# A change to a kernel

A Trainium2 kernel in Tile for eight cores. Each change is traced through the code before it is run; then its result is given, and at the end why.

## The inputs

From the reference program:

~~~python
D_MODEL = 1024
BATCH = 1
SEQ = 256
DEPTH = 2
GRID_W = 64
CTX_LEN = 256
N_MOD = 9
D_FF = 2816
N_BRANCH = 4
BRANCH_WIDTH = D_MODEL // 2
GLA_HEADS = 4
GLA_DV = BRANCH_WIDTH // GLA_HEADS
GLA_DK = GLA_DV // 2
GLA_RANK = 16
GLA_NORMALIZER = 16.0
GLA_CHUNK = 64
SGU_GROUPS = 4
SGU_GC = BRANCH_WIDTH // SGU_GROUPS
SGU_CHUNK = 128
FNET_GROUPS = 4
FNET_GC = BRANCH_WIDTH // FNET_GROUPS
CONV_TAPS = 3
EPS = 1e-6
IN_SIZES = (GLA_HEADS * GLA_DK, GLA_HEADS * GLA_DK, BRANCH_WIDTH, BRANCH_WIDTH, 2 * GLA_RANK,
            BRANCH_WIDTH, BRANCH_WIDTH, BRANCH_WIDTH, BRANCH_WIDTH, BRANCH_WIDTH, BRANCH_WIDTH)
COL_Q = GLA_HEADS * GLA_DK
COL_K = 2 * GLA_HEADS * GLA_DK
COL_V = COL_K + BRANCH_WIDTH
COL_R = COL_V + BRANCH_WIDTH
COL_A = COL_R + 2 * GLA_RANK
IN_WIDTH = COL_A + 6 * BRANCH_WIDTH
kernel_name = 'hybrid_gla_sgu_fnet_conv_dit_block'
_drawn_inputs = setup_float32
def setup_float32(seed: int = 0) -> dict:
    key = jax.random.key(0)
    ks = jax.random.split(key, 22)
    def nrm(k, shape, scale):
        return scale * jax.random.normal(k, shape, jnp.float32)
    return {
        'x': nrm(ks[0], (BATCH, SEQ, D_MODEL), 1.0),
        'c': nrm(ks[1], (BATCH, D_MODEL), 1.0),
        'ctx': nrm(ks[2], (BATCH, CTX_LEN, D_MODEL), 1.0),
        'c_ctx': nrm(ks[3], (D_MODEL,), 1.0),
        'w_ada': nrm(ks[4], (DEPTH, D_MODEL, N_MOD * D_MODEL), 0.5 * D_MODEL ** -0.5),
        'b_ada': nrm(ks[5], (DEPTH, N_MOD * D_MODEL), 0.02),
        'g_norm': 1.0 + nrm(ks[6], (DEPTH, 3, D_MODEL), 0.05),
        'w_ff1': nrm(ks[7], (DEPTH, 2, D_MODEL, D_FF), D_MODEL ** -0.5),
        'w_ff3': nrm(ks[8], (DEPTH, 2, D_MODEL, D_FF), D_MODEL ** -0.5),
        'w_ff2': nrm(ks[9], (DEPTH, 2, D_FF, D_MODEL), D_FF ** -0.5),
        'w_in': nrm(ks[10], (DEPTH, D_MODEL, IN_WIDTH), D_MODEL ** -0.5),
        'w_gla_a2': nrm(ks[11], (DEPTH, 2, GLA_RANK, GLA_HEADS * GLA_DK), GLA_RANK ** -0.5),
        'b_gla_a2': 2.0 + nrm(ks[12], (DEPTH, 2, GLA_HEADS * GLA_DK), 0.1),
        'g_gla_norm': 1.0 + nrm(ks[13], (DEPTH, GLA_HEADS, GLA_DV), 0.05),
        'w_sgu': nrm(ks[14], (DEPTH, SGU_GROUPS, SGU_CHUNK, SGU_CHUNK), 0.5 * SGU_CHUNK ** -0.5),
        'b_sgu': 1.0 + nrm(ks[15], (DEPTH, SGU_GROUPS, SGU_CHUNK), 0.1),
        'w_conv': nrm(ks[16], (DEPTH, CONV_TAPS, BRANCH_WIDTH), CONV_TAPS ** -0.5),
        'w_branch': nrm(ks[17], (DEPTH, N_BRANCH, BRANCH_WIDTH, D_MODEL), BRANCH_WIDTH ** -0.5),
        'w_gate': nrm(ks[18], (DEPTH, N_BRANCH, D_MODEL, D_MODEL), D_MODEL ** -0.5),
        'b_gate': nrm(ks[19], (DEPTH, N_BRANCH, D_MODEL), 0.02),
        'w_out': nrm(ks[20], (DEPTH, D_MODEL, D_MODEL), D_MODEL ** -0.5),
        'g_final': 1.0 + nrm(ks[21], (D_MODEL,), 0.05),
    }
def setup_float32(seed=0):
    import zlib
    import numpy as np
    out = dict(_drawn_inputs(seed))
    spreads = {}
    factors = {'b_gla_a2': 53.184, 'g_gla_norm': 7.203, 'b_gate': 8.0, 'w_gla_a2': 8.0, 'b_sgu': 2.702}
    for name, (base, spread) in spreads.items():
        noise = np.random.default_rng([zlib.crc32(name.encode()), seed]).standard_normal(out[name].shape)
        drawn = base * np.exp(spread * noise) if base else spread * noise
        out[name] = jnp.asarray(drawn.astype(out[name].dtype))
    for name, factor in factors.items():
        out[name] = (out[name] * factor).astype(out[name].dtype)
    return out
def setup_inputs():
    return {k: jnp.asarray(v).astype(jnp.bfloat16) for k, v in setup_float32(0).items()}
~~~

## The kernel

This version passes the check below. Parts that the changes do not touch are left out, as marked.

~~~python
import numpy as np
import ml_dtypes
import concourse.bass as bass
from concourse import mybir
BF = mybir.dt.bfloat16
F32 = mybir.dt.float32
ACT = mybir.ActivationFunctionType
ALU = mybir.AluOpType
GROUPS = [list(range(8))]
EPS = 1e-6
LEVELS = (64, 32, 16, 8, 4, 2, 1)
def input_shard_spec():
    eight = ("core_a", "core_b", "hbm")
    return {
        "x": (None, eight, None),
        "ctx": (None, eight, None),
        "w_ff1": (None, None, None, eight),
        "w_ff3": (None, None, None, eight),
        "w_ff2": (None, None, eight, None),
    }
def _constants():
    P = 128
    t = np.arange(P)
    S, T = t[:, None], t[None, :]
# ... lines 25 to 50 left out
        mb=np.concatenate(mb, axis=1),
        masks=np.concatenate(masks, axis=1),
    )
    offs, cols, o = {}, [], 0
    for k, v in parts.items():
        v = np.asarray(v, np.float32)
        offs[k] = (o, o + v.shape[1])
        o += v.shape[1]
        cols.append(v)
    table = np.concatenate(cols, axis=1).astype(ml_dtypes.bfloat16)
    cl = []
    for half in range(2):
        own = half * 128 + t
        other = (1 - half) * 128 + t
        sc = 1.0 / np.sqrt(256.0 * 128.0)
        blocks = []
        for f, sg in ((np.cos, 1.0), (np.sin, -1.0)):
            for src in (own, other):
                blocks.append(sg * sc * f(2 * np.pi * np.outer(src, own) / 256))
        cl.append(np.concatenate(blocks, axis=1))
    cl = np.stack(cl).astype(ml_dtypes.bfloat16)
    vec = np.zeros((2, P, 6), np.float32)
    fwd = (t < 64).astype(np.float32)
    for half in range(2):
        w = np.where(fwd > 0, half, 1 - half)
        vec[half, :, 0] = w
        vec[half, :, 1] = 1 - w
        vec[half, :, 2] = half
        vec[half, :, 3] = 1 - half
        vec[half, :, 4] = 1 - fwd
        vec[half, :, 5] = fwd
    return offs, table, cl, vec
class Plan:
    def __init__(self):
        self.clk = dict(pe=0.0, act=0.0, dve=0.0, pool=0.0)
        self.fin, self.acc, self.tags = {}, {}, {}
        self.coll = {}
        self.loads = []
        self.last = 0.0
    def alloc(self, t, tag, bufs):
        ring = self.tags.setdefault(tag, [])
        n = t.tensor.name
        self.fin[n] = self.acc[n] = 0.0
        if len(ring) >= bufs:
            old = min(ring, key=lambda o: self.acc[o])
            ring.remove(old)
            self.fin[n] = self.acc[n] = self.acc[old] + 0.15
        ring.append(n)
    def when(self, *aps):
        return max([self.fin.get(a.tensor.name, 0.0) for a in aps], default=0.0)
    def op(self, e, cost, outs, ins):
        t = max(self.clk[e], self.when(*outs) - 0.05 if e != "pe" else 0.0, self.when(*ins))
        for o in outs:
            t = max(t, self.fin.get(o.tensor.name, 0.0) if o.tensor.name not in self.wrote else 0.0)
        end = t + cost
        self.clk[e] = end
        vis = end + (0.2 if e == "pe" else 0.14)
        for o in outs:
            self.wrote.add(o.tensor.name)
            self.fin[o.tensor.name] = max(self.fin.get(o.tensor.name, 0.0), vis)
        for a in (*outs, *ins):
            self.acc[a.tensor.name] = max(self.acc.get(a.tensor.name, 0.0), vis)
        self.last = max(self.last, vis)
    wrote = set()
    def exchange(self, dst, src, stream, nbytes):
        t = max(self.when(src) + 0.45, self.coll.get(stream, 0.0) + 0.8)
        end = t + nbytes / 360e3 + 1.0
        self.coll[stream] = end
        self.acc[src.tensor.name] = max(self.acc.get(src.tensor.name, 0.0), end - 0.5)
        self.fin[dst.tensor.name] = self.acc[dst.tensor.name] = end
        self.last = max(self.last, end)
    def load(self, dst, nbytes, depth):
        t = max(self.loads[-1] if self.loads else 0.0, self.loads[-depth] + 2.0 if len(self.loads) >= depth else 0.0)
        end = max(t, self.when(dst) - 2.0) + nbytes / 330e3
        self.loads.append(end)
        self.fin[dst.tensor.name] = end + 2.2
class Modelled:
    def __init__(self, eng, name, plan):
        self.eng, self.name, self.plan = eng, name, plan
    def __getattr__(self, f):
        fn = getattr(self.eng, f)
        def call(*a, **k):
            aps = [v for v in (*a, *k.values()) if hasattr(v, "tensor")]
            outs = [aps[0]] + ([k["accum_out"]] if "accum_out" in k else [])
            ins = [v for v in aps if not any(v is o for o in outs)]
            n = aps[0].free_size()
            if self.name == "pe":
                cost = max(0.027, n * 0.00047 * (4 if aps[1].dtype == F32 else 1))
            elif self.name == "act":
                cost = 0.05 + n * 0.00096
            else:
                cost = 0.065 + n * 0.00104
            self.plan.op(self.name, cost, outs, ins)
            return fn(*a, **k)
        return call
class Tiles:
    def __init__(self, pool, plan, bufs):
        self.pool, self.plan, self.bufs = pool, plan, bufs
    def tile(self, shape, dtype, **k):
        t = self.pool.tile(shape, dtype, **k)
        self.plan.alloc(t, (id(self), k.get("tag") or k["name"]), k.get("bufs") or self.bufs)
        return t
def kernel(tc, ins, outs):
    nc = tc.nc
    plan = Plan()
    V0, A0, SP, PO = nc.vector, nc.scalar, nc.sync, nc.gpsimd
    V, A, PE = Modelled(V0, "dve", plan), Modelled(A0, "act", plan), Modelled(nc.tensor, "pe", plan)
    offs, table, cl_np, vec_np = _constants()
    tab_d = nc.inline_tensor(table, name="k_tab")
    cl_d = nc.inline_tensor(cl_np, name="k_cl")
    vec_d = nc.inline_tensor(vec_np, name="k_vec")
    from contextlib import ExitStack
    es = ExitStack()
    with es:
        cpool = Tiles(es.enter_context(tc.sbuf_pool(name="const", bufs=1)), plan, 1)
        wpool = Tiles(es.enter_context(tc.sbuf_pool(name="wts", bufs=1)), plan, 1)
        apool = Tiles(es.enter_context(tc.sbuf_pool(name="acts", bufs=1)), plan, 1)
        xpool = Tiles(es.enter_context(tc.sbuf_pool(name="xch", bufs=1)), plan, 1)
        ppool = Tiles(es.enter_context(tc.psum_pool(name="ps", bufs=8)), plan, 8)
        es.enter_context(tc.manual_schedule(engines={mybir.EngineType.PE}))
        def ps(shape, dt=F32):
            return ppool.tile(shape, dt, name="ps", tag="ps")
        def allgather(dst, src, stream):
            with tc.collective(replica_groups=GROUPS, shared_outs=[dst], sems=1, stream=stream) as cc:
                (recv,) = cc.sems
                inc = cc.remote_dma_broadcast_einops(dst, src, remote_sem=recv, repeat="R p f -> S p R f")
                cc.wait_inc(recv, inc, acquire=[dst])
            plan.exchange(dst, src, stream, dst.partition_size() * dst.free_size() * (4 if dst.dtype == F32 else 2))
        def alltoall(dst, src, stream):
            with tc.collective(replica_groups=GROUPS, shared_outs=[dst], sems=1, stream=stream) as cc:
                (recv,) = cc.sems
                inc = cc.remote_dma_broadcast_einops(dst, src, remote_sem=recv, rearrange="R p S f -> S p R f")
                cc.wait_inc(recv, inc, acquire=[dst])
            plan.exchange(dst, src, stream, dst.partition_size() * dst.free_size() * (4 if dst.dtype == F32 else 2))
        A0.preload_act_table_set("natural_log_exp_and_others")
        pid = SP.partition_id()
        grp = pid // 2
        half = pid % 2
        bp = pid // 4
        cq = pid % 4
        vpid = V0.partition_id()
        vhalf = vpid % 2
        flow = []
        IN_FLIGHT = 3
        def wload(out, in_, n, free=False):
            kk = out.shape[1]
            step = (kk + n - 1) // n
            for i in range(0, kk, step):
                j = min(kk, i + step)
                ins_ = SP.dma_start(out=out[:, i:j], in_=in_[:, i:j])
                if not free and len(flow) >= IN_FLIGHT:
                    tc.add_manual_dep(
                        ins_.ins, flow[-IN_FLIGHT].ins.name,
                        mybir.DependencyInfo(mybir.DependencyClass.Sync, mybir.DependencyReason.DATA),
                        reason="dma pacing",
                    )
                flow.append(ins_)
                p = out[:, i:j]
                plan.load(out, p.partition_size() * p.free_size() * 2, 99 if free else IN_FLIGHT)
        tab = cpool.tile([128, table.shape[1]], BF, name="tab")
        early = offs["cs"][0]
        def C(k):
            a, b = offs[k]
            return tab[:, a:b]
        crow = cpool.tile([16, 128], BF, name="crow")
        A0.dma_start(out=crow[0:8, :], in_=ins["c"][0, :].rearrange("(k p) -> k p", p=128))
        SP.dma_start(out=crow[8:16, :], in_=ins["c_ctx"].rearrange("(k p) -> k p", p=128))
        A0.dma_start(out=tab[:, :early], in_=tab_d[:, :early])
        xrow = []
        for s, nm in enumerate(("x", "ctx")):
            t = xpool.tile([32, 1024], BF, name="xrow", tag=f"snd{s}")
            A0.dma_start(out=t[:], in_=ins[nm][0])
            xrow.append(t)
        wada = {}
        def load_ada(l, part, n, free=False):
            w = (384, 768)[part]
            t = wada[l, part] = wpool.tile([128, 8, w], BF, name=f"wada{l}{part}", tag=f"wada{part}")
            off = pid * w + (0, 3072)[part]
            wload(t[:], ins["w_ada"][l, :, bass.ds(off, w)].rearrange("(k p) c -> p k c", p=128), n, free)
        load_ada(0, 0, 2, True)
        vra = cpool.tile([128, 128], BF, name="vra")
        A0.dma_start(out=vra[0:72, :], in_=ins["b_ada"][0].rearrange("(r p) -> r p", p=128))
        A0.dma_start(out=vra[72:120, :], in_=ins["g_norm"].rearrange("l n (k p) -> (l n k) p", p=128))
        vrb = cpool.tile([128, 128], BF, name="vrb")
        A0.dma_start(out=vrb[0:72, :], in_=ins["b_ada"][1].rearrange("(r p) -> r p", p=128))
        A0.dma_start(out=vrb[72:80, :], in_=ins["g_final"].rearrange("(k p) -> k p", p=128))
        ffw = {}
        def load_ffn(l, j, free=False):
            a = wpool.tile([128, 8, 352], BF, name="w1", tag="w1", bufs=2)
            b = wpool.tile([128, 8, 352], BF, name="w3", tag="w3", bufs=2)
            c = wpool.tile([128, 3, 1024], BF, name="w2", tag="w2", bufs=2)
            wload(a[:], ins["w_ff1"][l, j].rearrange("(k p) c -> p k c", p=128), 2, free)
            wload(b[:], ins["w_ff3"][l, j].rearrange("(k p) c -> p k c", p=128), 2, free)
            wload(c[:, 0:2, :], ins["w_ff2"][l, j, 0:256, :].rearrange("(k p) c -> p k c", p=128), 2)
            wload(c[0:96, 2:3, :], ins["w_ff2"][l, j, 256:352, :].rearrange("(k p) c -> p k c", p=96), 1)
            ffw[l, j] = (a, b, c)
        load_ffn(0, 0, True)
        vec = cpool.tile([128, 6], F32, name="vec")
        SP.dma_start(out=vec[:], in_=vec_d[bass.ds(half, 1)].rearrange("o p c -> (o p) c"))
        for l in range(2):
            for b in range(2):
                SP.dma_start(
                    out=vrb[80 + 4 * l + 2 * b : 82 + 4 * l + 2 * b, :],
                    in_=ins["b_gate"][l, bass.ds(bp * 2 + b, 1), bass.ds(cq * 256, 256)].rearrange("o (c p) -> (o c) p", p=128),
                )
            SP.dma_start(
                out=vrb[88 + 3 * l : 91 + 3 * l, :], in_=ins["w_conv"][l, :, bass.ds(grp * 128, 128)]
            )
            SP.dma_start(
                out=vrb[94 + l : 95 + l, :], in_=ins["g_gla_norm"][l, bass.ds(grp, 1), :]
            )
        load_ada(0, 1, 4)
        mxw, hold = {}, {}
        def load_mixer(l):
            d = {}
            win = ins["w_in"][l].rearrange("(k p) c -> p k c", p=128)
            d["wty"] = wpool.tile([128, 8, 512], BF, name="wty", tag="wty")
            off = pid * 512 + 512 + ((pid + 6) // 8) * 32
            wload(d["wty"][:], win[:, :, bass.ds(off, 512)], 4)
            d["wqk"] = wpool.tile([128, 8, 128], BF, name="wqk", tag="wqk")
            d["wa"] = wpool.tile([128, 8, 32], BF, name="wa", tag="wa")
            wload(d["wqk"][:, :, 0:64], win[:, :, bass.ds(grp * 64, 64)], 1)
            wload(d["wqk"][:, :, 64:128], win[:, :, bass.ds(grp * 64 + 256, 64)], 1)
            wload(d["wa"][:], win[:, :, 1536:1568], 1)
            if l == 1:
                d["wv"] = wpool.tile([128, 8, 128], BF, name="wv", tag="wv")
                wload(d["wv"][:], win[:, :, bass.ds(grp * 128 + 512, 128)], 1)
            else:
                wload(tab[:, early:].unsqueeze(1)[:, :, 0:1408], tab_d[:, early:early + 1408].rearrange("p (o c) -> p o c", o=1), 1)
                wload(tab[:, early:].unsqueeze(1)[:, :, 1408:2816], tab_d[:, early + 1408:early + 2816].rearrange("p (o c) -> p o c", o=1), 1)
                wload(tab[:, early:].unsqueeze(1)[:, :, 2816:], tab_d[:, early + 2816:].rearrange("p (o c) -> p o c", o=1), 1)
                cl = hold["cl"] = cpool.tile([128, 4, 128], BF, name="cl")
                SP.dma_start(out=cl[:], in_=cl_d[bass.ds(half, 1)].rearrange("o p (b c) -> (o p) b c", b=4))
            d["wa2"] = cpool.tile([128, 128], BF, name=f"wa2_{l}")
            PO.memset(d["wa2"][:], 0.0)
            d["ba2"] = cpool.tile([1, 2, 64], BF, name=f"ba2_{l}")
            for r in range(8):
                o = 32 * (r // 2) + 16 * (r % 2)
                SP.dma_start(
# ... lines 290 to 293 left out
            d["ws"] = cpool.tile([128, 128], BF, name=f"ws_{l}")
            SP.dma_start(out=d["ws"][:], in_=ins["w_sgu"][l, bass.ds(grp, 1)].rearrange("o i j -> (o i) j"))
            d["bs"] = cpool.tile([1, 128], BF, name=f"bs_{l}")
            SP.dma_start(out=d["bs"][:], in_=ins["b_sgu"][l, bass.ds(grp, 1), :])
            d["wg"] = wpool.tile([128, 2, 8, 256], BF, name="wg", tag="wg")
            d["wbr"] = wpool.tile([128, 2, 4, 256], BF, name="wbr", tag="wbr")
# ... lines 300 to 309 left out
            d["wo"] = wpool.tile([128, 2, 1024], BF, name="wo", tag="wo")
            wload(d["wo"][:], ins["w_out"][l, bass.ds(cq * 256, 256), :].rearrange("(k p) c -> p k c", p=128), 2)
            mxw[l] = d
        epsc = cpool.tile([128, 1], F32, name="epsc")
        V.memset(epsc[:], EPS)
        def sig_into(o, x, scale=-1.0, bias=0.0):
            A.activation(o, x, ACT.Exp, scale=scale, bias=bias)
            A.activation(o, o, ACT.Ln, bias=1.0)
            A.activation(o, o, ACT.Exp, scale=-1.0)
        def rsqrt(y, x):
            A.activation(y, x, ACT.Ln, bias=epsc[:])
            A.activation(y, y, ACT.Exp, scale=-0.5)
        pt = ps([128, 16], BF)
        PE.transpose(pt[:], crow[:], C("ident")[0:16, 0:16])
        csg = cpool.tile([128, 16], F32, name="csg")
        sig_into(csg[:], pt[:])
        csp = cpool.tile([128, 8, 2], BF, name="csp")
        V.tensor_tensor(
            csp[:].rearrange("p k s -> p s k"),
            csg[:].rearrange("p (s k) -> p s k", s=2), pt[:].rearrange("p (s k) -> p s k", s=2), ALU.mult,
        )
        sT = []
        for s in range(2):
            pt = ps([128, 8, 32], BF)
            for k in range(8):
                PE.transpose(pt[:, k, :], xrow[s][:, k * 128 : (k + 1) * 128], C("ident")[0:32, 0:32])
            t = cpool.tile([128, 8, 32], F32, name=f"sT{s}")
            V.tensor_copy(t[:], pt[:])
            sT.append(t)
        def vec_t(src, rows, nm):
            p = ps([128, 128], BF)
            PE.transpose(p[:, 0:rows], src[0:rows, :], C("ident")[0:rows, 0:rows])
            t = cpool.tile([128, rows], F32, name=nm)
            V.tensor_copy(t[:], p[:, 0:rows])
            return t
        mod, hT, mods = {}, {}, {}
        def adaln_mm(l, part, ntile):
            w = wada[l, part]
            pt = ps([128, ntile, 2])
            for t in range(ntile):
                for k in range(8):
                    PE.matmul(
                        pt[:, t, :], w[:, k, t * 128 : (t + 1) * 128], csp[:, k, :], start=(k == 0), stop=(k == 7)
                    )
            snd = cpool.tile([128, ntile * 2], F32, name=f"msnd{l}{part}")
            V.tensor_copy(snd[:], pt[:].rearrange("p t s -> p (t s)"))
            rcv = cpool.tile([128, 8, ntile * 2], F32, name=f"mrcv{l}{part}")
            allgather(rcv[:], snd[:], "m")
            return rcv
        def adaln_out(l, part, ntile, rcv, bias):
            m = cpool.tile([128, 8 * ntile, 2], F32, name=f"mod{l}{part}")
            V.tensor_tensor(
                m[:], rcv[:].rearrange("p r (t s) -> p (r t) s", s=2),
                bias.unsqueeze(2).to_broadcast([128, 8 * ntile, 2]), ALU.add,
            )
            mods[l, part] = m
        def mod_scale(l, n, sc):
            a = cpool.tile([128, 8, 2], F32, name=f"A{l}{n}")
            V.scalar_tensor_tensor(
                a[:], sc, 1.0, hold["gnorm"][:, l, n, :].unsqueeze(2).to_broadcast([128, 8, 2]), ALU.add, ALU.mult
            )
            return a
        def mod_first(l):
            m = mods[l, 0]
            g0 = cpool.tile([128, 8, 2], F32, name=f"G{l}0")
            mod[l, 0] = [mod_scale(l, 0, m[:, 8:16, :]), m[:, 0:8, :], g0]
            return g0, m
        def mod_gate(l):
            V.tensor_scalar(mod[l, 0][2][:], mods[l, 0][:, 16:24, :], 0.5, None, ALU.mult)
        def mod_rest(l):
            m = mods[l, 1]
            mod[l, 1] = [mod_scale(l, 1, m[:, 8:16, :]), m[:, 0:8, :], m[:, 16:24, :]]
            g2 = cpool.tile([128, 8, 2], F32, name=f"G{l}2")
            V.tensor_scalar(g2[:], m[:, 40:48, :], 0.5, None, ALU.mult)
            mod[l, 2] = [mod_scale(l, 2, m[:, 32:40, :]), m[:, 24:32, :], g2]
        def bcast(v, s):
            return v[:, :, s : s + 1].to_broadcast([128, 8, 32])
        tasks, events = [], {}
        def spawn(prio, gen, at=0.0):
            tasks.append([prio, len(tasks), gen, at, None])
        def run():
            while tasks:
                now = plan.clk["pe"]
                def ready(t):
                    if isinstance(t[4], str):
                        return max(t[3], events[t[4]]) if t[4] in events else None
                    return t[3]
                cand = [(ready(t), t) for t in tasks]
                cand = [(r, t) for r, t in cand if r is not None]
                assert cand, [t[4] for t in tasks]
                now = max(now, min(r for r, _ in cand))
                t = min((t for r, t in cand if r <= now + SLACK), key=lambda t: (t[0], t[1]))
                t[4] = None
                try:
                    y = next(t[2])
                except StopIteration:
                    tasks.remove(t)
                    continue
                t[3] = 0.0
                if isinstance(y, str):
                    t[4] = y
                elif isinstance(y, int):
                    t[0] = y
                elif y is not None:
                    t[3] = plan.when(*(y if isinstance(y, tuple) else (y,)))
        SLACK = 0.15
        def signal(ev, *aps):
            events[ev] = plan.when(*aps)
        def finish(gen):
            try:
                while True:
                    next(gen)
            except StopIteration as e:
                return e.value
        def rms(s):
            sq = apool.tile([128, 8, 32], BF, name="sq", tag=f"sq{s}")
            A.activation(sq[:], sT[s][:], ACT.Square)
            yield sq
            pm = ps([128, 32])
            for k in range(8):
                PE.matmul(pm[:], C("onesd"), sq[:, k, :], start=(k == 0), stop=(k == 7))
            rstd = apool.tile([128, 32], F32, name="rstd", tag=f"rstd{s}")
            rsqrt(rstd[:], pm[:])
            return rstd[:].unsqueeze(1).to_broadcast([128, 8, 32])
        def t_norm(s, l, n, rstd=None):
            sc, sh = mod[l, n][0], mod[l, n][1]
            xa = apool.tile([128, 8, 32], F32, name="xa", tag=f"xa{s}")
            if rstd is None:
                rstd = yield from rms(s)
            V.tensor_tensor(xa[:], sT[s][:], bcast(sc[:], s), ALU.mult)
            x2 = apool.tile([128, 8, 32], F32, name="x2", tag=f"x2{s}")
            V.tensor_tensor(x2[:], xa[:], rstd, ALU.mult)
            h = apool.tile([128, 8, 32], BF, name="hs", tag=f"hs{s}")
            V.tensor_tensor(h[:], x2[:], bcast(sh, s), ALU.add)
            t = xpool.tile([128, 8, 8, 32], BF, name="hT", tag=f"hT{s}")
            allgather(t[:].rearrange("p r k t -> p r (k t)"), h[:].rearrange("p k t -> p (k t)"), s)
            hT[s] = t
            yield t
        def proj(out, w, s):
            o = out.rearrange("p (r t) -> p r t", t=32)
            for k in range(8):
                PE.matmul(o, w(k), hT[s][:, :, k, :], start=(k == 0), stop=(k == 7))
        def t_tail(s, G, nk, lhs, mov, done=None):
            snd = xpool.tile([128, 8, 8, 32], BF, name="ysnd", tag=f"snd{s}")
            for b in range(4):
                p = ps([128, 2, 256])
                for d in range(2):
                    dt = 2 * b + d
                    for k in range(nk):
                        PE.matmul(p[:, d, :], lhs(k, dt), mov(k), start=(k == 0), stop=(k == nk - 1))
                for d in range(2):
                    dt = 2 * b + d
                    o = snd[:, :, dt, :]
                    i = p[:, d, :].rearrange("p (s t) -> p s t", t=32)
                    g = G[:, dt, s : s + 1]
                    if d == 0:
                        V.tensor_scalar(o, i, g, None, ALU.mult)
                    else:
                        A.activation(o, i, ACT.Copy, scale=g)
                if b < 3:
                    yield
            if done:
                signal(done)
            rcv = xpool.tile([128, 8, 8, 32], BF, name="yrcv", tag=f"rcv{s}", bufs=2)
            alltoall(rcv[:].rearrange("p r d t -> p r (d t)"), snd[:].rearrange("p r d t -> p r (d t)"), s)
            yield rcv
            p = ps([128, 8, 32])
            for r in range(8):
                PE.matmul(p[:], C("ident"), rcv[:, r], start=(r == 0), stop=(r == 7))
            V.tensor_tensor(sT[s][:], sT[s][:], p[:], ALU.add)
            yield sT[s]
        def t_ffn(s, l, j, n, done=None):
            w1, w3, w2 = ffw[l, j]
            yield w1, w3, hT[s]
            gT = apool.tile([128, 3, 256], BF, name="gT", tag=f"gT{s}")
            sp = ((0, 128), (128, 128), (256, 96))
            sas = {}
            for w, m in ((0, 0), (0, 1), (1, 0), (0, 2), (1, 1), (1, 2)):
                m0, mw = sp[m]
                p = ps([128, 256])
                proj(p[0:mw], lambda k: (w1, w3)[w][:, k, m0 : m0 + mw], s)
                if w == 0:
                    sa = sas[m] = apool.tile([128, 256], F32, name="sa", tag=f"sa{s}", bufs=2)
                    sig_into(sa[0:mw], p[0:mw])
                    V.tensor_tensor(sa[0:mw], sa[0:mw], p[0:mw], ALU.mult)
                else:
                    V.tensor_tensor(gT[0:mw, m, :], sas[m][0:mw], p[0:mw], ALU.mult)
                yield (gT, w2) if (w, m) == (1, 2) else None
            kw = (128, 128, 96)
            yield from t_tail(
                s, mod[l, n][2], 3,
                lambda k, dt: w2[0 : kw[k], k, dt * 128 : (dt + 1) * 128],
                lambda k: gT[0 : kw[k], k, :], done,
            )
        def transp(dst, src, rows=128):
            PE.transpose(dst, src, C("ident")[0:rows, 0:rows])
        def t_gla_prep(s, l, natural, g):
            d = mxw[l]
            yield d["wa"], d["wqk"]
            pa = ps([128, 256])
            o = pa[:].rearrange("p (r t) -> p r t", t=32)
            for k in range(8):
                q = k % 4
                PE.matmul(
                    o[32 * q : 32 * q + 32], d["wa"][:, k, :], hT[s][:, :, k, :],
                    start=(k < 4), stop=(k >= 4), skip_group_check=True,
                )
            order = token_order(natural)
            aT = apool.tile([128, 2, 128], BF, name="aT", tag=f"aT{s}")
            for o in range(2):
                V.tensor_copy(aT[:, o, :], pa[:, order[o]])
            yield
            pqk = ps([128, 256])
            proj(pqk[:], lambda k: d["wqk"][:, k, :], s)
            kT = apool.tile([128, 2, 128], BF, name="kT", tag=f"kT{s}")
            qT = apool.tile([128, 128], BF, name="qT", tag=f"qT{s}")
            for o in range(2):
                V.tensor_copy(kT[0:64, o, :], pqk[64:128, order[o]])
            if not natural:
                V.tensor_copy(kT[64:128, 0, :], pqk[64:128, order[0]])
                V.tensor_scalar(qT[0:64, :], pqk[0:64, order[0]], 0.125, None, ALU.mult)
                V.tensor_scalar(qT[64:128, :], pqk[0:64, order[0]], 0.125, None, ALU.mult)
            yield aT
            pl = ps([128, 2, 128])
            for o in range(2):
                PE.matmul(pl[:, o, :], aT[:, o, :], d["wa2"][:], start=True, stop=False)
                PE.matmul(
                    pl[:, o, :], C("ones")[0:1, :], d["ba2"][:].rearrange("o r c -> o (r c)"), start=False, stop=True
                )
            ab = apool.tile([128, 256], F32, name="ab", tag=f"ab{s}")
            plf = pl[:].rearrange("p o c -> p (o c)")
            A.activation(ab[:], plf, ACT.Abs)
            A.activation(ab[:], ab[:], ACT.Exp, scale=-1.0)
            A.activation(ab[:], ab[:], ACT.Ln, bias=1.0)
            gg = apool.tile([128, 256], F32, name="gg", tag=f"gg{s}")
            gh = apool.tile([128, 2, 2, 64], BF, name="gh", tag=f"gh{s}")
            gl = apool.tile([128, 2, 2, 64], BF, name="gl", tag=f"gl{s}")
            ghf = gh[:].rearrange("p o r c -> p (o r c)")
            V.scalar_tensor_tensor(ghf, plf, 0.0, ab[:], ALU.min, ALU.subtract)
            V.scalar_tensor_tensor(gg[:], plf, 0.0, ab[:], ALU.min, ALU.subtract)
            V.tensor_tensor(gl[:].rearrange("p o r c -> p (o r c)"), gg[:], ghf, ALU.subtract)
            pkt = ps([128, 2, 64], BF)
            for o in range(2):
                transp(pkt[:, o, :], kT[0:64, o, :], 64)
            kt = apool.tile([128, 2, 64], BF, name="kt", tag=f"kt{s}")
            V.tensor_copy(kt[:], pkt[:])
            yield gl, gh, kt
            pk = ps([128, 2, 2, 64])
            for r, mk in enumerate(("mkf", "mkb")):
                PE.matmul(pk[:, :, r, :], C(mk), gh[:, :, r, :], start=True, stop=False)
                PE.matmul(pk[:, :, r, :], C(mk), gl[:, :, r, :], start=False, stop=True)
            pt = ps([128, 2])
            for o in range(2):
                PE.matmul(pt[:, o : o + 1], gh[:, o].rearrange("p r c -> p (r c)"), C("ones")[:, 0:1], start=True, stop=False)
                PE.matmul(pt[:, o : o + 1], gl[:, o].rearrange("p r c -> p (r c)"), C("ones")[:, 0:1], start=False, stop=True)
            ek = apool.tile([128, 2, 2, 64], BF, name="ek", tag=f"ek{s}")
            A.activation(ek[:], pk[:], ACT.Exp, scale=1.0 / 16)
            tot = apool.tile([128, 2], F32, name="tot", tag=f"tot{s}")
            V.tensor_copy(tot[:], pt[:])
            kh = apool.tile([128, 2, 2, 64], BF, name="kh", tag=f"kh{s}")
# ... lines 570 to 573 left out
        def t_gla_levels(s, g):
            E = apool.tile([128, 8, 128], BF, name="E", tag=f"E{s}")
# ... lines 576 to 588 left out
            Q = apool.tile([128, 8, 128], BF, name="Q", tag=f"Q{s}")
            K = apool.tile([128, 7, 128], BF, name="K", tag=f"K{s}")
# ... lines 591 to 594 left out
        def local_v(s, l, order):
# ... lines 596 to 598 left out
            vf = apool.tile([128, 2, 128], BF, name="vf", tag="vf")
# ... lines 600 to 605 left out
            vt = apool.tile([128, 2, 128], BF, name="vt", tag=f"vt{s}")
# ... lines 607 to 609 left out
        def token_order(natural):
            if natural:
                return [slice(0, 128), slice(128, 256)]
            return [bass.ds(vhalf * 128, 128), bass.ds((1 - vhalf) * 128, 128)]
        def final_state(l, kv_own, kv_oth, tot, ci):
            tt = apool.tile([128, 2], F32, name="tt", tag="tt")
            V.tensor_tensor(tt[:, 0:1], tot[:, 1:2], vec[:, ci + 1 : ci + 2], ALU.mult)
            V.tensor_tensor(tt[:, 1:2], tot[:, 0:1], vec[:, ci : ci + 1], ALU.mult)
            te = apool.tile([128, 2], F32, name="te", tag="te")
            A.activation(te[:], tt[:], ACT.Exp, scale=1.0 / 16)
            s1 = apool.tile([128, 128], F32, name="s1", tag="s1")
            V.tensor_scalar(s1[:], kv_own, te[:, 0:1], None, ALU.mult)
            s0 = cpool.tile([128, 128], F32, name=f"s0_{l}")
            V.scalar_tensor_tensor(s0[:], kv_oth, te[:, 1:2], s1[:], ALU.mult, ALU.add)
            hold["s0", l] = s0
            signal(f"state{l}", s0)
        def t_ctx_state(l):
            g = {}
            vt = yield from local_v(1, l, token_order(True))
            yield from t_gla_prep(1, l, True, g)
            pkv = ps([128, 2, 128])
            for o in range(2):
                PE.matmul(pkv[:, o, :], g["kh"][:, o].rearrange("p r c -> p (r c)"), vt[:, o, :], start=True, stop=True)
            final_state(l, pkv[:, 0, :], pkv[:, 1, :], g["tot"], 4)
            yield
        def t_front(s, l, x):
            d = mxw[l]
            yield d["wty"], hT[s]
            snd = xpool.tile([128, 4, 2, 256], BF, name="psnd", tag=f"snd{s}")
# ... lines 639 to 646 left out
            rcv = xpool.tile([128, 8, 2, 128], BF, name="prcv", tag=f"rcv{s}", bufs=2)
# ... lines 648 to 653 left out
        def t_gates(s, l, x):
            d = mxw[l]
            th = apool.tile([128, 2, 2, 256], BF, name="th", tag=f"th{s}")
            x["th"] = th
            yield d["wg"], hT[s]
            for b in range(2):
                for ct in range(2):
# ... lines 661 to 663 left out
                    e = apool.tile([128, 256], F32, name="ge", tag="ge", bufs=2)
# ... lines 665 to 669 left out
        def t_gla(s, l, x):
# ... lines 671 to 674 left out
            Si = apool.tile([128, 128], BF, name="Si", tag=f"Si{s}")
            yield from t_gla_levels(s, g)
            Q, K = g["Q"], g["K"]
            MA = apool.tile([128, 15, 128], BF, name="MA", tag=f"MA{s}")
# ... lines 679 to 696 left out
            if s == 1:
# ... lines 698 to 700 left out
                vt = apool.tile([128, 2, 128], BF, name="vt", tag="vt1")
# ... lines 702 to 708 left out
            else:
                pv = ps([128, 128], BF)
                transp(pv[:], rcv[:, 0, 1, :])
                vo = apool.tile([128, 128], BF, name="vo", tag="vo")
# ... lines 713 to 715 left out
                vt = apool.tile([128, 1, 128], BF, name="vt", tag="vt0")
# ... lines 717 to 720 left out
                kvo = apool.tile([128, 128], F32, name="kvo", tag="kvo")
                V.tensor_copy(kvo[:], pkv[:])
                te = apool.tile([128, 1], F32, name="tex", tag="tex")
                A.activation(te[:], tot[:, 1:2], ACT.Exp, scale=1.0 / 16)
            rt = apool.tile([128, 128], F32, name="rt", tag=f"rt{s}")
            sig_into(rt[:], rcv[:, 1, 0, :])
            sr = apool.tile([128, 128], F32, name="sr", tag=f"sr{s}")
            V.tensor_tensor(sr[:], rt[:], rcv[:, 1, 0, :], ALU.mult)
            yield
            if s == 0:
                yield f"state{l}"
                s0 = hold["s0", l]
                t1 = apool.tile([128, 128], F32, name="sm1", tag="sm1")
# ... lines 734 to 741 left out
            ss = apool.tile([128, 1], F32, name="oss", tag=f"oss{s}")
            sq = apool.tile([128, 128], F32, name="osq", tag=f"osq{s}")
            A.activation(sq[:], po[:], ACT.Square, scale=128.0 ** -0.5, accum_out=ss[:])
            rs = apool.tile([128, 1], F32, name="ors", tag=f"ors{s}")
            rsqrt(rs[:], ss[:])
            on = apool.tile([128, 128], BF, name="on", tag=f"on{s}")
# ... lines 748 to 755 left out
        def t_rest(s, l, x):
# ... lines 757 to 762 left out
            zr = apool.tile([128, 128], F32, name="zr", tag=f"zr{s}")
            A.copy(zr[:], pz[:])
            st = apool.tile([128, 6], F32, name="bst", tag=f"bst{s}")
            V.bn_stats(st[:], zr[:])
            ag = apool.tile([128, 2], F32, name="bag", tag=f"bag{s}")
            V.bn_aggr(ag[:], st[:])
            rv = apool.tile([128, 1], F32, name="brv", tag=f"brv{s}")
            rsqrt(rv[:], ag[:, 1:2])
            z = apool.tile([128, 128], BF, name="z", tag=f"z{s}")
# ... lines 772 to 775 left out
            xc = apool.tile([128, 2, 256], BF, name="xc", tag=f"xc{s}")
            A.copy(xc[:], px[:])
            cw = hold["wconv"]
            if s == 0:
                zp = apool.tile([128, 2, 66], BF, name="zp0", tag=f"zp0{s}")
# ... lines 781 to 785 left out
            else:
                zp = apool.tile([128, 1, 130], BF, name="zp1", tag=f"zp1{s}")
# ... lines 788 to 797 left out
            y = apool.tile(shp, F32, name="cy", tag=f"cy{s}")
# ... lines 799 to 821 left out
        def t_back(s, l, x, done):
# ... lines 823 to 825 left out
            yield x["ev"] + "o"
            snd = xpool.tile([128, 2, 4, 256], BF, name="bsnd", tag=f"snd{s}")
            for b in (1, 0):
                V.tensor_copy(
                    snd[:, b], br[:, 2 * b : 2 * b + 2, :].rearrange("p b t -> p (b t)").unsqueeze(1).to_broadcast([128, 4, 256])
                )
            rcv = xpool.tile([128, 8, 2, 128], BF, name="brcv", tag=f"rcv{s}", bufs=2)
            alltoall(
                rcv[:].rearrange("p r b t -> p r (b t)"), snd[:].rearrange("p b q t -> p (b q) t"), s
            )
            yield rcv
            yield x["ev"] + "g"
            th = x["th"]
            m = apool.tile([128, 2, 256], BF, name="m", tag=f"m{s}")
            for ct in range(2):
                tm = []
                for b in range(2):
                    p = ps([128, 2, 128])
                    for g in range(4):
                        PE.matmul(
                            p[:], d["wbr"][:, b, g, ct * 128 : (ct + 1) * 128], rcv[:, 2 * g : 2 * g + 2, b, :],
                            start=(g == 0), stop=(g == 3),
                        )
                    t = apool.tile([128, 256], F32, name="tm", tag=f"tm{b}")
                    V.tensor_tensor(t[:], th[:, b, ct, :], p[:].rearrange("p h t -> p (h t)"), ALU.mult)
                    tm.append(t)
                V.tensor_tensor(m[:, ct, :], tm[0][:], tm[1][:], ALU.add)
                yield m if ct else None
            yield from t_tail(
                s, mod[l, 1][2], 2,
                lambda k, dt: d["wo"][:, k, dt * 128 : (dt + 1) * 128],
                lambda k: m[:, k, :], done,
            )
        def t_mixer(s, l, pr, done):
            x = dict(ev=f"m{s}{l}", br=apool.tile([128, 4, 128], BF, name="br", tag=f"br{s}"))
            spawn(pr[0], t_gla(s, l, x))
            spawn(pr[2], t_rest(s, l, x))
            spawn(pr[1], t_gates(s, l, x))
            yield from t_front(s, l, x)
            yield pr[2]
            yield from t_back(s, l, x, done)
        def mixer_consts(l):
            d = mxw[l]
            p = ps([128, 128], BF)
            transp(p[:], d["ws"][:])
            d["wsT"] = cpool.tile([128, 128], BF, name=f"wsT{l}")
            V.tensor_copy(d["wsT"][:], p[:])
        def setup_b():
            vtb = vec_t(vrb, 96, "vtb")
            hold["vtb"] = vtb
            hold["gfin"] = vtb[:, 72:80]
            bg = cpool.tile([128, 8], F32, name="bg")
            V.tensor_scalar(bg[:], vtb[:, 80:88], -1.0, None, ALU.mult)
            hold["bg"] = bg
            hold["wconv"] = vtb[:, 88:94]
            hold["ggla"] = vtb[:, 94:96]
        rstd0 = [finish(rms(0)), finish(rms(1))]
        rcv0 = adaln_mm(0, 0, 3)
        vta = vec_t(vra, 120, "vta")
        hold["gnorm"] = vta[:, 72:120].rearrange("p (l n k) -> p l n k", l=2, n=3)
        load_mixer(0)
        def t_ada0():
            yield wada[0, 1]
            r = adaln_mm(0, 1, 6)
            setup_b()
            yield r
            adaln_out(0, 1, 6, r, vta[:, 24:72])
            mod_rest(0)
            signal("ada0")
        def t_ada1():
            vtb = hold["vtb"]
            r = adaln_mm(1, 0, 3)
            yield r
            adaln_out(1, 0, 3, r, vtb[:, 0:24])
            mod_first(1)
            mod_gate(1)
            r = adaln_mm(1, 1, 6)
            yield r
            adaln_out(1, 1, 6, r, vtb[:, 24:72])
            mod_rest(1)
            signal("ada1")
        def t_load():
            load_ffn(0, 1)
            yield "ada0"
            load_ada(1, 0, 2)
            load_ada(1, 1, 4)
            yield "f00_0"
            yield "f00_1"
            load_ffn(1, 0)
            yield wada[1, 0], wada[1, 1]
            yield from t_ada1()
            yield "x00_0"
            yield "x00_1"
            load_mixer(1)
            signal("mx1")
            yield "f01_0"
            yield "f01_1"
            load_ffn(1, 1)
            signal("ff11")
        def t_x():
            yield from t_norm(0, 0, 0, rstd0[0])
            yield from t_ffn(0, 0, 0, 0, "f00_0")
            yield "ada0"
            yield from t_norm(0, 0, 1)
            yield from t_mixer(0, 0, (0, 1, 0), "x00_0")
            yield from t_norm(0, 0, 2)
            yield "ffw01"
            yield from t_ffn(0, 0, 1, 2, "f01_0")
            yield "ada1"
            yield from t_norm(0, 1, 0)
            yield from t_ffn(0, 1, 0, 0)
            yield from t_norm(0, 1, 1)
            yield "mx1"
            yield from t_mixer(0, 1, (0, 1, 0), "x10_0")
            yield from t_norm(0, 1, 2)
            yield "ff11"
            yield from t_ffn(0, 1, 1, 2)
        def t_c():
            yield from t_norm(1, 0, 0, rstd0[1])
            mod_gate(0)
            yield from t_ffn(1, 0, 0, 0, "f00_1")
            yield "ada0"
            yield from t_norm(1, 0, 1)
            yield from t_mixer(1, 0, (0, 3, 2), "x00_1")
            yield from t_norm(1, 0, 2)
            yield "ffw01"
            yield from t_ffn(1, 0, 1, 2, "f01_1")
            yield "ada1"
            yield from t_norm(1, 1, 0)
            yield from t_ffn(1, 1, 0, 0)
            yield from t_norm(1, 1, 1)
            yield "mx1"
            yield from t_ctx_state(1)
        adaln_out(0, 0, 3, rcv0, vta[:, 0:24])
        mod_first(0)
        signal("ffw01")
        spawn(0, t_x())
        spawn(0, t_c())
        spawn(1, t_ada0())
        spawn(4, t_load())
        run()
        rstd = finish(rms(0))
        xa = apool.tile([128, 8, 32], F32, name="xa", tag="xa0")
        V.tensor_tensor(xa[:], sT[0][:], hold["gfin"].unsqueeze(2).to_broadcast([128, 8, 32]), ALU.mult)
        xo = apool.tile([128, 8, 32], BF, name="xo", tag="xo")
        V.tensor_tensor(xo[:], xa[:], rstd, ALU.mult)
        pf = ps([32, 8, 128], BF)
        for k in range(8):
            transp(pf[:, k, :], xo[:, k, :])
        orow = xpool.tile([32, 1024], BF, name="orow", tag="hT1")
        V.tensor_copy(orow[:], pf[:].rearrange("p k d -> p (k d)"))
        oall = wpool.tile([32, 8, 1024], BF, name="oall", tag="wada1")
        allgather(oall[:], orow[:], 0)
        SP.dma_start(out=outs[0][0].rearrange("(r p) c -> p r c", p=32), in_=oall[:])
~~~

## The check

Each version is built for the chip and then run in the instruction-level simulator with its race detector on. The run must end, and the outputs must be finite and agree with the reference within bounds. A version can fail by a data race, a semaphore race, a deadlock, NaN or inf, wrong values, a read of memory that it has not written, or a refusal by the build. The simulator fills memory that was never written with NaN and refuses most reads of bytes that still belong to an earlier tile. Tile gives a tile its slot at its first write; tiles of one tag take their slots in the order in which the code first writes them, while other ready work may be reordered; a deadlock over slots is found when the kernel is built.

## Change 1, to the kernel above

~~~diff
--- before.py
+++ after.py
@@ -167,7 +167,7 @@
         apool = Tiles(es.enter_context(tc.sbuf_pool(name="acts", bufs=1)), plan, 1)
         xpool = Tiles(es.enter_context(tc.sbuf_pool(name="xch", bufs=1)), plan, 1)
         ppool = Tiles(es.enter_context(tc.psum_pool(name="ps", bufs=8)), plan, 8)
-        es.enter_context(tc.manual_schedule(engines={mybir.EngineType.PE}))
+        es.enter_context(tc.manual_schedule(engines={mybir.EngineType.PE, mybir.EngineType.Activation, mybir.EngineType.DVE}))
         def ps(shape, dt=F32):
             return ppool.tile(shape, dt, name="ps", tag="ps")
         def allgather(dst, src, stream):
@@ -946,7 +946,7 @@
             yield from t_ffn(1, 0, 0, 0, "f00_1")
             yield "ada0"
             yield from t_norm(1, 0, 1)
-            yield from t_mixer(1, 0, (0, 3, 2), "x00_1")
+            yield from t_mixer(1, 0, (2, 3, 2), "x00_1")
             yield from t_norm(1, 0, 2)
             yield "ffw01"
             yield from t_ffn(1, 0, 1, 2, "f01_1")
@@ -960,7 +960,7 @@
         mod_first(0)
         signal("ffw01")
         spawn(0, t_x())
-        spawn(0, t_c())
+        spawn(2, t_c())
         spawn(1, t_ada0())
         spawn(4, t_load())
         run()
~~~

### Trace

1. The hunks, in order.
 - `manual_schedule(engines={PE, Activation, DVE})`: ScalarE and VectorE instructions now keep the order the code writes them in, as PE's did. No buffer, shape or semaphore is renamed.
 - `t_mixer(1, 0, (2, 3, 2), ...)`: the priority of `t_gla(1, 0)` goes from 0 to 2.
 - `spawn(2, t_c())`: the context stream goes from priority 0 to 2, which moves its instructions relative to `t_x` (0) and `t_ada0` (1).

2. Hunk 1. Is a later accessor of an old tile now stuck behind a new tile's first write? `tm{b}` is written and consumed with no yield between. The `sa` ring of 2 takes m=0,1,2, and m=0 is consumed at (1,0) before m=2's sigmoid at (0,2), so it closes. The `w1` ring is gated by `f00_0`/`f00_1`. The insides of `t_gla`, `t_rest` and `t_gates` are partly left out and stay undecided.

3. Hunk 3. `run()` picks `min(... key=lambda t: (t[0], t[1]))` among tasks ready by `now + SLACK`. Which side effects does `t_c` hold that others need? After `t_norm(1, 0, 0, ...)` it calls `mod_gate(0)`, whose `V.tensor_scalar(mod[l, 0][2][:], ...)` is the only write to tile `G00`. `mod_first(0)` only creates `g0`. The reader in `t_x` is `t_tail` through `mod[l, n][2]`: `g = G[:, dt, s : s + 1]`. No event links the two, so ready times and priority decide.

4. Model times in µs for loads, at 330e3 bytes/µs. `wada00` is two pieces of 393216 B ending at 2.4, visible at 4.6. `w1` ends at 4.6 and `w3` at 6.7. The `w2` pieces, paced by 3, end at 7.5, 8.4 and 9.3, visible at 11.5. `wada[0,1]` is four pieces ending at 10.7, 11.9, 13.1 and 14.3, visible at about 16.5.

5. Start of the streams. `adaln_mm(0,0,3)` runs 24 matmuls from 4.6 to about 5.25. The copy and exchange end near 7.2, and `adaln_out` plus `mod_scale` near 7.65. `t_x` does three VectorE operations of 256 elements to about 9.1. Its allgather of 524288 B ends near 12.0. `t_ada0` runs and yields `wada[0, 1]`, ready at 16.5. `t_c` runs its norm on VectorE behind `t_x` and yields `hT[1]`, ready near 13.2. `t_load` runs `load_ffn(0, 1)` and waits for `ada0`.

6. From 12.0, `t_x` enters `t_ffn`. Each of six projections is 8 matmuls of 256 columns, about 0.96, and yields `None` except the last. `t_x` therefore stays ready at priority 0, and PE's model clock reaches 12.9 after the first, 14.9 after the third, and 17.75 after the last. `t_c`, ready since 13.2, is passed over each time. The last yield is `(gT, w2)`: PE visibility 0.2, a VectorE multiply of 0.33 and 0.14 put it near 18.4, beyond 17.75 + 0.15.

7. Who runs at 17.75? `t_ada0` is ready (16.5) with priority 1; `t_c` is ready (13.2) with priority 2. Before the change, `t_c` had priority 0, ran here, and wrote `G00`. Now `t_ada0` runs `adaln_mm(0, 1, 6)`: 48 matmuls at 0.027, about 1.3, then `setup_b()`. PE stands near 19.1, past 18.4.

8. The next pick is `t_x`, priority 0. `t_tail` emits b=0: `V.tensor_scalar(o, i, g, None, ALU.mult)` and `A.activation(o, i, ACT.Copy, scale=g)` read `G00`. For b=1 and 2 it yields `None` and continues, then sends the alltoall. `mod_gate(0)` has not been traced yet. Does tracking repair it? A dependency tracker orders a read after earlier-traced writes only. VectorE's order is also now as written, and the Trainium skill's VectorE page calls its queue strict FIFO, so the write follows the read. The tile has no content, nor even a slot, at that read.

9. Sensitivity. `t_ada0` would have to be over 1.3 later, or the projections that much earlier, to let `t_c` in first. The sizes above are read from printed lines, so the margin is fair.

10. Hunk 2 shifts `t_gla(1, 0)` later. `t_back` still waits on `x["ev"] + "o"`, so that use stays event-ordered; unseen lines limit more.

11. Weighing: step 8 is met first and lies in the traced program itself. The gate tile `G00` is read before its only write. An unwritten read is the forecast, with NaN or a slot deadlock as other possible appearances of the same fault.

Verdict before the run: it reads memory that it has not written, or goes out of bounds (chance of passing: 8 in 100).

### Result

The version read memory that it had not written, or went out of bounds.

~~~text
concourse.bass_interp.WorkerFailure: Worker process crashed during simulation: 1 (exit code 1), 2 (exit code 1), 3 (exit code 1), 4 (exit code 1), 5 (exit code 1), 6 (exit code 1), 7 (exit code 1), 8 (exit code 1)
Worker 1 raised RuntimeError: Attempt to read data for sbuf tensor G00_300 (id: 42) accessed memory that's uninitialized
(The other workers' errors are in this exception's `raised`, and on stderr.)
~~~

## Trying a fix

Steps 3, 7 and 8 already found it. `G00_300` in the message is the tile `g0` named `G{l}0`, and the eight crashed workers are the eight cores, all built from one trace. The repair must trace the only write, `mod_gate(0)`, ahead of both streams' reads, whatever their priorities.

~~~diff
--- before.py
+++ after.py
@@ -943,5 +943,4 @@
         def t_c():
             yield from t_norm(1, 0, 0, rstd0[1])
-            mod_gate(0)
             yield from t_ffn(1, 0, 0, 0, "f00_1")
             yield "ada0"
@@ -959,4 +958,5 @@
         adaln_out(0, 0, 3, rcv0, vta[:, 0:24])
         mod_first(0)
+        mod_gate(0)
         signal("ffw01")
         spawn(0, t_x())
~~~

`mods[0, 0]` and `G00` exist once `mod_first(0)` returns, so the gate is written before either task is spawned. Layer 1 already calls `mod_gate(1)` right after `mod_first(1)`. No tile or semaphore is added. The remaining risk is a second fault behind the first: three engines in written order with the context stream late could expose a slot deadlock in left-out parts of the mixer. The printed handovers are covered by events, which favours a pass. Chance of passing: 81 in 100.

The patched version passed the check.

The run confirms that the three changed lines pass with `mod_gate(0)` moved before the spawns; the patched version was not run on a chip. The patch cures the fault and keeps the change whole; the gate's multiply now precedes both first norms on VectorE. The forecast's "printed handovers are covered by events" is false: `signal("ffw01")` is traced before `t_load` fills `ffw[0, 1]`, a place to mend.

## Why change 1 failed

A read written before the write gets no dependency on it. `mod_first(0)` only creates the tile, and no event ties `t_c`, which wrote it, to the `t_tail` of `t_x`. Before the change, `t_c` at priority 0 was picked over `t_ada0` while `t_x` waited for `gT`, and so the gate was written ahead of that read. A chip would be harmed: the gate would be whatever bytes SBUF held, giving wrong results.

The trace in hindsight. The forecast was right, by the real cause. Steps 3 and 8 decided it. Step 4's times are false: `Plan.load` starts a piece no earlier than `self.when(dst) - 2.0`, which puts each later piece of one tile at least 0.2 after the end of the piece before. `wada00` therefore ends near 2.6 and is visible near 4.8, and `wada[0,1]` is visible near 17.7, not 16.5. With PE near 17.9 after the last projection, `t_ada0` is still ready and is still picked in step 7, but the margin of step 9 is about 0.4, not 1.3. Step 8 also names the wrong page: the skill's PSUM and TensorE pages call the VectorE queue strict FIFO. Steps 5 to 7 are model estimates that lean on SLACK and costs; no run printed the resume order, but the message agrees with it. Step 11's "NaN or a slot deadlock as other possible appearances" is settled: the message is an uninitialized read. Steps 2 and 10 left doubts resting on left-out lines; the patched version, with the three changed lines intact, passed, so those doubts close for the simulator. No run showed a second fault.

To carry over. When task priorities change in a generator scheduler that fixes program order, list each tile one task writes and another reads, and check that an event, code that runs before the tasks are spawned, or the reader's own code, not priority, puts the write first.
